# A change to a kernel

A Trainium2 kernel in raw Bass. Each change is traced through the code before it is run; then its result is given, and at the end why.

## The inputs

From the reference program:

~~~python
D_MODEL = 1024
BATCH = 1
SEQ = 256
DEPTH = 2
CHUNK = 64
N_MIXERS = 4
N_A = len(range(0, DEPTH, N_MIXERS))
N_B = len(range(1, DEPTH, N_MIXERS))
N_C = len(range(2, DEPTH, N_MIXERS))
N_D = len(range(3, DEPTH, N_MIXERS))
EPS = 1e-6
Q_BLOCK = 128
MLA_HEADS = 16
MLA_NOPE = 64
MLA_ROPE = 32
MLA_QK = MLA_NOPE + MLA_ROPE
MLA_V = 64
MLA_Q_RANK = 384
MLA_KV_RANK = 256
ROPE_BASE = 10000.0
ML_HEADS = 4
ML_QK = D_MODEL // 8
ML_V = D_MODEL // 4
GATE_CAP = 15.0
GLA_HEADS = 4
GLA_K = D_MODEL // 8
GLA_V = D_MODEL // 4
GLA_GATE_RANK = 16
GLA_TAU = 16.0
CONV_WIDTH = 31
D_FF = 4 * D_MODEL
N_A_LAYERS = DEPTH // 2
N_B_LAYERS = DEPTH - N_A_LAYERS
D_FF_2 = 2816
CONV_WIDTH_2 = 3
N_HEADS = 16
N_KV_GROUPS = 4
HEADS_PER_GROUP = N_HEADS // N_KV_GROUPS
HEAD_DIM = D_MODEL // N_HEADS
N_BRANCH = 3
CMP_BLOCK = 32
CMP_STRIDE = 16
CMP_HIDDEN = 2 * HEAD_DIM
SLC_BLOCK = 64
N_SELECT = 16
WINDOW = 512
N_BUCKETS = 32
MAX_EXACT = N_BUCKETS // 2
MAX_DISTANCE = 4096
NEG = -1e30
def setup_inputs(seed=0):
    out = dict(first_inputs(seed))
    for name, value in second_inputs(seed + 1).items():
        if name != "x":
            out[name + "_2"] = value
    return out
def setup_inputs(seed=0):
    import zlib
    import numpy as np
    out = dict(_drawn_inputs(seed))
    spreads = {}
    factors = {'norm_mix': 2.83,
     'mla_q_norm': 8.0,
     'mla_kv_norm': 8.0,
     'mla_q_gain': 8.0,
     'mla_k_gain': 8.0,
     'mlstm_head_norm': 6.938,
     'ffn1_norm_2': 8.0,
     'mix_norm_2': 3.63,
     'ffn2_norm_2': 21.486,
     'attn_q_norm_2': 27.336,
     'kv_norm_2': 26.603,
     'k_norm_2': 23.448,
     'cmp_pe_k_2': 106.845,
     'cmp_pe_v_2': 199.555,
     'rel_bias_2': 29.062}
    for name, (base, spread) in spreads.items():
        noise = np.random.default_rng([zlib.crc32(name.encode()), seed]).standard_normal(out[name].shape)
        drawn = base * np.exp(spread * noise) if base else spread * noise
        out[name] = __import__('jax').numpy.asarray(drawn.astype(out[name].dtype))
    for name, factor in factors.items():
        out[name] = (out[name] * factor).astype(out[name].dtype)
    return out
~~~

## The kernel

This version passes the check below. Parts that the changes do not touch are left out, as marked.

~~~python
from contextlib import ExitStack
import numpy as np
import concourse.bass as bass
from concourse import mybir
F32 = mybir.dt.float32
F32R = mybir.dt.float32r
ACT = mybir.ActivationFunctionType
ALU = mybir.AluOpType
AX_X = mybir.AxisListType.X
P = 128
S = 256
TB = S // P
D = 1024
KD = D // P
BLK = 8
TILE = BLK * P
RING = 4
BANK = 512
# ... lines 19 to 21 left out
H, NOPE, ROPE, VD = 16, 64, 32, 64
# ... lines 23 to 31 left out
G, HG, DH = 4, 4, 64
NC, CSTRIDE, CBLOCK = 15, 16, 32
# ... lines 34 to 44 left out
TILE0, OUT0 = {}, {}
# ... lines 46 to 59 left out
COPIES = 16
CONST = {}
# ... lines 62 to 92 left out
    for tb in range(TB):
# ... lines 94 to 96 left out
def build(nc, x_in, tiles, vecs, rows, consts, rel_bias, w1c_k, w1c_v, w2c_k, w2c_v, y_out):
    ctx = ExitStack()
    with ctx:
        def sb(name, shape, dt=F32):
            return ctx.enter_context(nc.sbuf_tensor(name, shape, dt))
        def sem(name):
            return ctx.enter_context(nc.semaphore(name))
        raw = [sb(f"raw{s}", [P, TILE]) for s in range(RING)]
# ... lines 105 to 113 stand in the diff
        sil = [sb(f"sil{s}", [P, S]) for s in range(2)]
        vec = sb("vec", [P, N_VEC])
        row = sb("row", [P, N_ROW])
        con = sb("con", [P, N_CONST])
        ones = sb("ones", [P, P])
        eps = sb("eps", [P, 1])
        std = sb("std", [P, 64])
        rstd = sb("rstd", [P, 64])
        ssq = sb("ssq", [P, S])
# ... lines 123 to 137 stand in the diff
        def part(at, n):
            return arena[:, at:at + n]
        psum = ctx.enter_context(nc.psum_tensor("psum", [P, 8 * BANK], F32))
        def bank(b, a=0, z=BANK, p=slice(None)):
            return psum[p, b * BANK + a:b * BANK + z]
# ... lines 143 to 145 left out
        ident = const("ident", 0, P)
# ... lines 147 to 150 left out
        out_read = sem("out_read")
# ... lines 152 to 159 left out
        xhi_ready, xs_ready = sem("xhi_ready"), sem("xs_ready")
# ... lines 161 to 166 left out
        bias_done, bias_out, bias_in = sem("bias_done"), sem("bias_out"), sem("bias_in")
        head_sq, head_sum, head_std = sem("head_sq"), sem("head_sum"), sem("head_std")
        head_k, a_mask, a_rope = sem("head_k"), sem("a_mask"), sem("a_rope")
        a_keys, pool_step = sem("a_keys"), sem("pool_step")
        a_st, a_turn, a_qkT, a_s, a_max, a_exp = (sem(f"a_{n}") for n in ("st", "turn", "qkT", "s", "max", "exp"))
        a_pT, a_pTs, a_pv, a_o = (sem(f"a_{n}") for n in ("pT", "pTs", "pv", "o"))
        o_turn = {n: sem(f"turn_{n}") for n in ("o_a", "o_m", "o_n")}
        m_gates, m_tanh, m_rows, m_at, m_cols, m_floor, m_bcd, m_st, m_logw, m_exp, m_ptd = (
            sem(f"m_{n}") for n in ("gates", "tanh", "rows", "at", "cols", "floor", "bcd", "st", "logw", "exp", "ptd"))
        m_one_, m_num, m_hd, m_sqd, m_stdd, m_gated = (sem(f"m_{n}") for n in ("one", "num", "hd", "sqd", "stdd", "gated"))
# ... lines 177 to 185 stand in the diff
        SCALED = ["down_0", "down_1", "out_0", "out_1", "out_2", "out_3"]
        for name, _, outs in STAGES:
# ... lines 188 to 194 left out
        POOL_TILES = [(TILE0["uq"], TILE0["wo_a"] + RING), (TILE0["mgate"] + RING, TILE0["wo_m"] + RING), (TILE0["ngate"] + RING, TILE0["wo_n"] + RING)]
# ... lines 196 to 214 left out
        HEAD_SQ = [(k_tok[:, tb * 1024:(tb + 1) * 1024], NOPE, 2 * H + tb * H) for tb in range(TB)] + [(kr_tok, ROPE, 4 * H)]
# ... lines 216 to 275 left out
        no_tok = part(2048, TB * D)
        n_gate = part(4096, TB * 3 * H)
        n_sq = part(4224, TB * 512)
        n_r = part(6272, TB * H)
# ... lines 280 to 294 stand in the diff
        TO_COLUMNS = ["mix_0", "cq", "mix_1", "kvn", "mid_1"]
# ... lines 296 to 302 left out
        XS0, n_xs = {}, 0
        for name in ["mix_0", "cq", "o_a", "ffn_0", "mix_1", "o_m", "ffn_1", "pre_0", "mid_0", "post_0", "kvn", "pre_1", "mid_1",
                     "o_n", "post_1"]:
            XS0[name] = n_xs
# ... lines 307 to 312 stand in the diff
            return t[:, k * 2 * S + S:(k + 1) * 2 * S]
        bias_dram = nc.dram_tensor("bias_dram", (H, COPIES, 2 * S), F32, kind="Internal").ap()
        block = ctx.enter_context(nc.Block())
# ... lines 316 to 341 left out
        def _(pool):
# ... lines 343 to 347 left out
            def take_lo(s, t):
                pool.wait_ge(hi_ready, t + 1)
                pool.tensor_tensor(w_lo[s][:, :], raw[s][:, :], w_hi[s][:, :].bitcast(F32), ALU.subtract).then_inc(lo_ready, 1)
            def stage(h, first):
                def cols(t, size):
# ... lines 353 to 375 left out
            for t in range(TILE0["wo_a"], POOL_TILES[0][1]):
                take_lo(t % RING, t)
            pool.wait_ge(lo_ready, POOL_TILES[1][0])
# ... lines 379 to 395 stand in the diff
                if isinstance(q, int) and t + RING * q >= N_TILES:
                    return
                s = t % RING
                act.wait_ge(tile_loaded[s], (q + (t // RING + 1)) * 16)
                if t >= RING:
                    act.wait_ge(tile_done, q * RING + (t + 1 - RING))
                act.activation(w_hi[s][:, :], raw[s][:, :], ACT.Copy).then_inc(hi_ready, 1)
            def root(name):
# ... lines 404 to 415 left out
            def residual_one(name):
# ... lines 417 to 494 left out
            def mla():
# ... lines 496 to 509 left out
                def squares(n):
                    src = HEAD_SQ[n][0]
# ... lines 512 to 535 left out
                def exps(i, u):
                    act.wait_ge(a_max, i * 4 + (u + 1))
                    for tb, (a, z) in enumerate([(0, P), (P, 3 * P)]):
                        act.activation(prob[u % 2][:, a:z], bank(score_bank[u % 2], a, z), ACT.Exp, scale=at(rstd, i * 4 + (tb * H + u), 1),
                                       bias=nmx[u][:, tb:tb + 1], accum_out=rsum[u][:, tb:tb + 1]).then_inc(a_exp, 1)
# ... lines 541 to 548 left out
                act.activation(std[:, 0:2 * H], ss[:, 0:2 * H], ACT.Sqrt, bias=eps[:, 0:1], scale=1.0 / QK).then_inc(head_std, 1)
# ... lines 550 to 553 left out
                heads_loop(act, lambda i, u: ahead(turned, i, u, 3), lambda i, u: ahead(probs_turned, i, u, 1),
                           lambda i, u: ahead(exps, i, u, 2))
                out_hi("o_a")
# ... lines 557 to 563 stand in the diff
                used("mgate", 2)
# ... lines 565 to 569 left out
                act.activation(m_nb, m_tf, ACT.Exp, scale=-GATE_CAP).then_inc(m_tanh, 1)
# ... lines 571 to 576 left out
                def exps(h):
                    act.wait_ge(m_logw, h + 1)
                    act.activation(m_w[h], m_w[h], ACT.Exp).then_inc(m_exp, 1)
# ... lines 580 to 589 left out
                def gates(g):
                    for tb in range(TB):
                        o = OUT0["mo"] + 2 * g + tb
                        act.wait_ge(tile_done, TILE0["mo"] + 4 * g + 4)
                        act.wait_ge(out_read, o)
                        act.activation(m_o[:, tb * D + g * 512:tb * D + (g + 1) * 512], bank(o % 4), ACT.Sigmoid,
                                       scale=rstd[:, tb:tb + 1]).then_inc(out_read, 1)
# ... lines 597 to 638 left out
            def nsa():
# ... lines 640 to 644 left out
                def gates():
                    act.wait_ge(n_gturn, 1)
                    act.wait_ge(n_root, 1)
                    for tb in range(TB):
                        ins = act.activation(n_gate[:, tb * 3 * H:(tb + 1) * 3 * H], bank(7, tb * 3 * H, (tb + 1) * 3 * H), ACT.Exp,
# ... lines 650 to 664 stand in the diff
                        act.activation(n_qTa[:, (2 * g + b) * 512:(2 * g + b + 1) * 512], bank(4 + b), ACT.Copy).then_inc(n_qTd, 1)
                def compressed_exps(g):
                    act.wait_ge(n_clog, g + 1)
# ... lines 668 to 716 stand in the diff
            for k in range(KD):
# ... lines 718 to 760 left out
        def _(dve):
# ... lines 762 to 766 left out
            def take_lo(t, q=0):
                if isinstance(q, int) and t + RING * q >= N_TILES:
                    return
                s = t % RING
                if isinstance(q, int) and t + RING * q in (first for first, _ in DVE_TILES if first):
                    dve.wait_ge(lo_ready, t + RING * q)
                dve.wait_ge(hi_ready, q * RING + (t + 1))
                dve.tensor_tensor(w_lo[s][:, :], raw[s][:, :], hi_of(w_hi[s][:, :]), ALU.subtract).then_inc(lo_ready, 1)
# ... lines 775 to 806 left out
            def token_major(name, outs, dst, tiles_, col=0):
                for o in range(outs):
# ... lines 809 to 812 left out
                    src = bank((OUT0[name] + o) % 4)
                    if len(d.shape) == 3:
                        src = src.rearrange("p (n d) -> p n d", d=DH)
# ... lines 816 to 931 left out
                    steps.base, steps.n = 0, start + 16 * (KD // 4)
# ... lines 933 to 939 stand in the diff
                plain("dq", 3, lambda o: cqf[:, o * S:(o + 1) * S], lo=True)
# ... lines 941 to 951 left out
                at_ = CONST["onehot"]
                for j in range(2):
                    dve.tensor_copy(qkT[j][QK:QK + TB, :], con[QK:QK + TB, at_:at_ + 2 * S]).then_inc(a_mask, 1)
                def head_sums(n):
                    src, d, first = HEAD_SQ[n]
# ... lines 957 to 1009 left out
                def outputs(i, u):
                    dve.wait_ge(a_exp, i * 8 + 2 * (u + 1))
                    then(dve.reciprocal(rinv[u], rsum[u]))
                    dve.wait_ge(a_pv, i * 4 + (u + 1))
                    for tb in range(TB):
                        col = tb * P + u % 2 * VD
                        ins = dve.tensor_scalar(at(o_tok, i * (4 * VD) + (tb * H * VD + u * VD), VD), bank(6 + u % 2, col, col + VD),
                                                rinv[u][:, tb:tb + 1], None, ALU.mult)
                    ins.then_inc(a_o, 1)
# ... lines 1019 to 1030 left out
            def mlstm():
# ... lines 1032 to 1065 left out
                def values(g):
                    v4 = m_v.rearrange("p (t h c) -> p t h c", t=TB, h=MH)
                    for tb in range(TB):
                        dve.wait_ge(tile_done, TILE0["mv"] + 4 * g + 4)
                        dve.tensor_scalar(v4[:, tb, 2 * g:2 * g + 2, 0:MV], bank((OUT0["mv"] + 2 * g + tb) % 4).rearrange("p (h c) -> p h c", h=2),
                                          rstd[:, tb:tb + 1], None, ALU.mult).then_inc(out_read, 1)
# ... lines 1072 to 1139 left out
                then(dve.tensor_tensor(gains, gains, row[:, ROW["nq"]:ROW["nq"] + DH].unsqueeze(1).to_broadcast([P, 2, DH]), ALU.mult))
# ... lines 1141 to 1145 left out
            def keys_turned():
                dve.wait_ge(c_kt, 1)
                for b in range(2):
                    dve.tensor_copy(kT[:, b * 512:(b + 1) * 512], bank(6 + b)).then_inc(c_kT, 1)
# ... lines 1150 to 1154 left out
            def compressed():
                dve.wait_ge(c_kcstdd, 1)
# ... lines 1157 to 1162 stand in the diff
                    out, keys_, rms = (t[rows, :].rearrange("p (g e c) -> p g e c", g=2, e=2)[:, :, e, :]
                                       for t in (kcT, bank(6, 0, G * NC), c_kcr))
                    ins = dve.scalar_tensor_tensor(out=out, in0=keys_, scalar=vec[rows, g:g + 1], in1=rms, op0=ALU.mult, op1=ALU.mult)
# ... lines 1166 to 1172 stand in the diff
                gate4 = n_gate.rearrange("p (t h b) -> p t h b", t=TB, b=3)
# ... lines 1174 to 1180 stand in the diff
                    then(dve.reciprocal(n_gate, n_gate))
                def evacuate(g):
                    for tb in range(TB):
                        dve.wait_ge(tile_done, TILE0["nq"] + 4 * g + 4)
                        dve.tensor_scalar(nq_tok[:, tb * D + g * 512:tb * D + (g + 1) * 512], bank((OUT0["nq"] + 2 * g + tb) % 4),
                                          n_nr8[:, tb:tb + 1], None, ALU.mult).then_inc(out_read, 1)
                def query_sums(g):
                    for tb in range(TB):
                        dve.wait_ge(n_sqd, 2 * g + tb + 1)
                        dve.tensor_reduce(n_ss[:, 16 * g + 8 * tb:16 * g + 8 * tb + 8],
                                          n_sq[:, tb * 512:(tb + 1) * 512].rearrange("p (n d) -> p n d", d=DH), AX_X, ALU.add).then_inc(n_sum, 1)
                def query_scales(g):
                    dve.wait_ge(n_std_, g + 1)
                    then(dve.reciprocal(n_r[:, 16 * g:16 * g + 16], std[:, 32 + 16 * g:32 + 16 * g + 16]))
                    for tb in range(TB):
                        q = nq_tok[:, tb * D + g * 512:tb * D + (g + 1) * 512].rearrange("p (n d) -> p n d", d=DH)
# ... lines 1197 to 1206 stand in the diff
                                                ALU.add)
                    then(ins)
                    for tb, (cl, c, _) in enumerate(views):
                        ins = dve.tensor_reduce(cmx3[:, tb, 8 * g:8 * g + 8], cl, AX_X, ALU.min)
                    then(ins)
# ... lines 1212 to 1217 stand in the diff
                    for tb, c in enumerate((NC0, NC)):
                        ins = dve.tensor_reduce(crs3[:, tb, mine], cl3[tb][:, mine, 0:c], AX_X, ALU.add)
                    then(ins)
                    then(dve.reciprocal(crs3[:, :, mine], crs3[:, :, mine]))
# ... lines 1222 to 1243 stand in the diff
                def outputs(k, e):
                    h = 2 * k + e
                    dve.wait_ge(n_pv, h + 1)
# ... lines 1247 to 1251 left out
                    if h >= 4:
                        dve.wait_ge(n_added, h - 3)
                    dve.tensor_tensor(n_br[h % 4].rearrange("p (n d) -> p n d", d=DH), pv[:, :, 0:DH],
                                      sc.unsqueeze(2).to_broadcast([P, 4, DH]), ALU.mult).then_inc(n_od, 1)
                narrow("ngate", 3 * H)
# ... lines 1257 to 1286 stand in the diff
                rest_x(lo_part(xs, k), x[:, k * S:(k + 1) * S], vec[:, g:g + 1], hi_part(xs, k), k + 1)
# ... lines 1288 to 1329 left out
        def _(pe):
# ... lines 1331 to 1416 left out
            def residual_one(name, src, ready, between=None):
# ... lines 1418 to 1462 left out
                return ins
# ... lines 1464 to 1473 stand in the diff
                feature("dkv", 2, "mix_0")
# ... lines 1475 to 1478 left out
                token_major("uk", 2, KKV, KQ, "cq", os_, "cq", {0: lambda: turn_narrow("kr", ROPE).then_inc(a_rope, 1)})
                token_major("uq", 3, KQ, 0, "cq", os_)
                token_major("uv", 2, KKV, KQ, None, os_)
                def turn(i, u):
# ... lines 1483 to 1486 left out
                    for n, src in enumerate((q_st, k_st)):
                        src = src[u // 2].rearrange("p (t h d) -> p t h d", t=TB, h=2)
                        for tb in range(TB):
                            at_ = (n * TB + tb) * P
                            ins = pe.transpose(bank(turn_bank[u % 2], at_, at_ + P, slice(0, QK)), src[:, tb, u % 2, :], ident)
                    ins.then_inc(a_turn, 1)
                def scores(i, u):
                    pe.wait_ge(a_qkT, i * 4 + (u + 1))
                    if not (isinstance(i, int) and 4 * i + u < 2):
                        pe.wait_ge(a_exp, i * 8 + 2 * (u - 1))
                    qk, b = qkT[u % 2][0:QK + TB, :], score_bank[u % 2]
                    pe.matmul(bank(b, 0, P), qk[:, 0:P], qk[:, S:S + P], start=True, stop=True)
                    pe.matmul(bank(b, P, 3 * P), qk[:, P:S], qk[:, S:2 * S], start=True, stop=True).then_inc(a_s, 1)
                def turn_probs(i, u):
                    pe.wait_ge(a_exp, i * 8 + 2 * (u + 1))
                    if not (isinstance(i, int) and 4 * i + u < 2):
                        pe.wait_ge(a_pTs, i * 4 + (u - 1))
                    for n in range(3):
                        ins = pe.transpose(bank(4 + u % 2, n * P, (n + 1) * P), prob[u % 2][:, n * P:(n + 1) * P], ident)
                    ins.then_inc(a_pT, 1)
                def values(i, u):
# ... lines 1508 to 1527 left out
            def mlstm():
# ... lines 1529 to 1535 left out
                def scores(h):
# ... lines 1537 to 1585 left out
            def compressed():
                pe.wait_ge(c_gelu, 1)
                pe.wait_ge(c_kT, 2)
                pe.matmul(bank(6, 0, G * NC), w2c[0], c_hid[0], start=True, stop=True).then_inc(c_kc, 1)
                pe.wait_ge(c_gelu, 2)
                pe.matmul(bank(7, 0, DH, slice(0, G * NC)), c_hid[1], w2c[1][:, 0:DH], start=True, stop=True).then_inc(c_vcd, 1)
            def compressed_sums():
                pe.wait_ge(c_kcsqd, 1)
                pe.matmul(bank(5, 64, 64 + G * NC), const("blockdiag", 0, P), c_kcsq, start=True, stop=True).then_inc(c_kcss, 1)
            def nsa():
# ... lines 1596 to 1657 stand in the diff
                        ins.then_inc(n_pT, 1)
                def values(k, e):
                    h, w = 2 * k + e, (2 * k + e) % G
                    pe.wait_ge(n_pTd, 2 * h + 2)
                    if k:
# ... lines 1663 to 1709 stand in the diff
            residual_one("wo_a", os_, after(xs_ready, XS0["o_a"]), turn_others("o_a", o_tok, (a_o, H)))
# ... lines 1711 to 1724 left out
            nsa_kv()
# ... lines 1726 to 1732 stand in the diff
    k, m = w.shape[0] // P, w.shape[1] // P
# ... lines 1734 to 1750 left out
def kernel(**inputs):
# ... lines 1752 to 1798 left out
    rows = np.concatenate([a["mla_q_gain"][0], a["mla_k_gain"][0], a["attn_q_norm_2"][0], a["k_norm_2"][1], a["k_norm_2"][2]])
# ... lines 1800 to 1811 left out
~~~

## The check

Each version is built for the chip and then run in the instruction-level simulator with its race detector on. The run must end, and the outputs must be finite and agree with the reference within bounds. A version can fail by a data race, a semaphore race, a deadlock, NaN or inf, wrong values, a read of memory that it has not written, or a refusal by the build. The simulator fills memory that was never written with NaN and refuses most reads of bytes that still belong to an earlier tile.

## Change 1, to the kernel above

~~~diff
--- before.py
+++ after.py
@@ -105,9 +105,6 @@
         w_hi = [sb(f"w_hi{s}", [P, TILE], F32R) for s in range(RING)]
         w_lo = [sb(f"w_lo{s}", [P, TILE], F32R) for s in range(RING)]
         x = sb("x", [P, KD * S])
-        with nc.sbuf_tensor("w1c_all", [P, 2 * 16 * P], F32) as w1c_all:
-            pass
-        xs = sb("xs", [P, KD * 2 * S], F32R)
         half = [sb(f"half{s}", [P, S]) for s in range(4)]
         fsum = [sb(f"fsum{s}", [P, S]) for s in range(4)]
         sq = [sb(f"sq{s}", [P, S]) for s in range(4)]
@@ -123,15 +120,18 @@
         stdb = sb("stdb", [P, S])
         rb = sb("rb", [P, S])
         rs = sb("rs", [P, S])
-        with nc.sbuf_tensor("os", [P, KD * 2 * S], F32R) as os_:
-            pass
-        bias = sb("bias", [P, H * S])
         relb = sb("relb", [BUCKETS + 1, H])
         bias_row = sb("bias_row", [H, 2 * S])
         kT = sb("kT", [P, 4 * S])
         vtok = sb("vtok", [P, TB * 2 * G * (DH + 1) + P - DH - 1])
         kcT = sb("kcT", [P, G * NC])
-        vc = sb("vc", [G * NC, G * DH])
+        vc = sb("vc", [P, G * DH])
+        with nc.sbuf_tensor("os", [P, KD * 2 * S], F32R) as os_:
+            pass
+        bias = sb("bias", [P, H * S])
+        with nc.sbuf_tensor("w1c_all", [P, 2 * 16 * P], F32) as w1c_all:
+            pass
+        xs = sb("xs", [P, KD * 2 * S], F32R)
         with nc.sbuf_tensor("hs", [P, FF1 * 2 * S], F32R) as hs:
             pass
         arena = sb("arena", [P, FF1 * 2 * S])
@@ -177,9 +177,8 @@
         c_loaded, c_sqd, c_sum, c_std, c_bias, c_gelu, c_kc, c_kcsqd, c_kcss, c_kcstdd = (
             sem(f"c_{n}") for n in ("loaded", "sqd", "sum", "std", "bias", "gelu", "kc", "kcsqd", "kcss", "kcstdd"))
         c_kn, c_kt, c_kT, c_hd, c_vcd, c_end = (sem(f"c_{n}") for n in ("kn", "kt", "kT", "hd", "vcd", "end"))
-        n_gturn, n_sqd, n_sum, n_std_, n_root, n_scaled, n_turn, n_qTd, n_cs, n_clog, n_cexp, n_cT, n_cTs, n_cpv, n_co = (
-            sem(f"n_{n}") for n in ("gturn", "sqd", "sum", "std", "root", "scaled", "turn", "qTd", "cs", "clog", "cexp", "cT", "cTs",
-                                    "cpv", "co"))
+        n_gturn, n_sqd, n_sum, n_std_, n_root, n_scaled, n_turn, n_qTd, n_clog, n_cexp, n_cTs, n_co = (
+            sem(f"n_{n}") for n in ("gturn", "sqd", "sum", "std", "root", "scaled", "turn", "qTd", "clog", "cexp", "cTs", "co"))
         n_s, n_log, n_exp, n_pT, n_pTd, n_pv, n_od, n_added, n_oo = (
             sem(f"n_{n}") for n in ("s", "log", "exp", "pT", "pTd", "pv", "od", "added", "oo"))
         half0, hid0, sil0, n_half, n_hid, n_sil = {}, {}, {}, 0, 0, 0
@@ -280,15 +279,15 @@
         n_ss = part(6304, TB * H)
         n_qTa = part(6336, 2 * D)
         n_br = [part(14720 + S * j, S) for j in range(4)]
-        n_sum2 = [part(15744 + P * j, P) for j in range(2)]
         n_nr, n_nr8 = (part(16000 + 32 * j, TB) for j in range(2))
-        n_l = [part(8896 + 768 * j, 768) for j in range(2)]
+        n_l = [w1c_all[:, 768 * j:768 * (j + 1)] for j in range(4)]
+        n_oc = w1c_all[:, 3072:3072 + TB * 512]
         n_p = [part(10432 + 768 * j, 768) for j in range(2)]
-        n_pTs = [part(11968 + 768 * j, 768) for j in range(2)]
+        n_pTs = [part(11968 + 768 * j, 768) for j in range(2)] + [part(8896 + 768 * j, 768) for j in range(2)]
         n_mn, n_ri, n_sc = ([part(13504 + 16 * j + 4 * w, 4) for w in range(4)] for j in range(3))
         n_cl = [part(13568 + H * NC * tb, H * NC) for tb in range(TB)]
         n_cmx, n_crs, n_csc = (part(14048 + TB * H * j, TB * H) for j in range(3))
-        n_cpT = arena[0:G * NC, 14144:14144 + 2 * S]
+        n_cpT = part(14144, 2 * S)
         NORMS = ["mix_0", "cq", "ffn_0", "mix_1", "ffn_1", "pre_0", "mid_0", "post_0", "kvn", "mid_1", "post_1"]
         NEXT = dict(zip(RES, NORMS[2:]))
         TO_ROWS = [n for n in NORMS if n not in ("cq", "mid_1")]
@@ -307,6 +306,12 @@
             n_xs += KQ + KKV if name == "cq" else KD
         SQ0 = {"mix_0": 0, "cq": KD} | {name: KD + 1 + KD * j for j, name in enumerate(RES)}
         vtok3 = vtok[:, 0:TB * 2 * G * (DH + 1)].rearrange("p (n c) -> p n c", c=DH + 1)
+        PAIRS = H // 2
+        n_bank = [(OUT0["nq"] + j) % 4 for j in range(4)]
+        SIDE = 384
+        o_bank = [(OUT0["wo_n"] + 2) % 4, (OUT0["wo_n"] + 3) % 4, 4, 5, 6, 7, 4, 5]
+        def out_bank(name, k):
+            return o_bank[k] if name == "o_n" else 5 + k % 3
         def hi_part(t, k):
             return t[:, k * 2 * S:k * 2 * S + S]
         def lo_part(t, k):
@@ -379,17 +384,26 @@
             for t in range(*POOL_TILES[1]):
                 take_lo(t % RING, t)
             pool.wait_ge(lo_ready, POOL_TILES[2][0])
-            for t in range(*POOL_TILES[2]):
+            for t in range(POOL_TILES[2][0], POOL_TILES[2][1] - 1):
                 take_lo(t % RING, t)
             no4 = no_tok.rearrange("p (t h d) -> p t h d", t=TB, h=H)
-            for h in range(H):
-                both = n_sum2[h % 2].rearrange("p (t d) -> p t d", t=TB)
+            oc4 = n_oc.rearrange("p (t h d) -> p t h d", t=TB, h=H // 2)
+            def branches(h):
                 br = n_br[h % 4].rearrange("p (t b d) -> p t b d", t=TB, b=2)
                 pool.wait_ge(n_od, h + 1)
-                pool.tensor_tensor(both, br[:, :, 0, :], br[:, :, 1, :], ALU.add).then_inc(n_added, 1)
-                pool.wait_ge(n_co, 1 + h // 8)
-                pool.wait_ge(n_added, h + 1)
-                pool.tensor_tensor(no4[:, :, h, :], both, no4[:, :, h, :], ALU.add).then_inc(n_oo, 1)
+                pool.tensor_tensor(no4[:, :, h, :], br[:, :, 0, :], br[:, :, 1, :], ALU.add).then_inc(n_added, 1)
+            def with_compressed(k):
+                mine, theirs = no4[:, :, 2 * k:2 * k + 2, :], oc4[:, :, 2 * (k % 4):2 * (k % 4) + 2, :]
+                pool.wait_ge(n_co, 2 * (1 + k // 4))
+                pool.wait_ge(n_added, 2 * k + 2)
+                pool.tensor_tensor(mine, mine, theirs, ALU.add).then_inc(n_oo, 1)
+            for k in range(PAIRS):
+                if k == 1:
+                    take_lo((POOL_TILES[2][1] - 1) % RING, POOL_TILES[2][1] - 1)
+                branches(2 * k)
+                branches(2 * k + 1)
+                for done in {2: (0, 1, 2), 3: (3,), 6: (4, 5, 6), 7: (7,)}.get(k, ()):
+                    with_compressed(done)
         @block.scalar
         def _(act):
             def split(t, q=0):
@@ -557,7 +571,7 @@
             def out_hi(name, chunks=range(KD), gain=None):
                 for k in chunks:
                     act.wait_ge(o_turn[name], k + 1)
-                    act.activation(hi_part(os_, k), bank(5 + k % 3, 0, S), ACT.Copy,
+                    act.activation(hi_part(os_, k), bank(out_bank(name, k), 0, S), ACT.Copy,
                                    scale=1.0 if gain is None else vec[:, gain + k:gain + k + 1]).then_inc(xhi_ready, 1)
             def mlstm():
                 root("mix_1")
@@ -650,15 +664,16 @@
                                              scale=n_nr[:, tb:tb + 1])
                     ins.then_inc(n_gates, 1)
                 def squares(g):
-                    act.wait_ge(out_read, OUT0["nq"] + 2 * g + 2)
                     if g:
                         act.wait_ge(n_sum, 2)
                     for tb in range(TB):
+                        act.wait_ge(out_read, OUT0["nq"] + 2 * g + tb + 1)
                         act.activation(n_sq[:, tb * 512:(tb + 1) * 512], nq_tok[:, tb * D + g * 512:tb * D + (g + 1) * 512],
                                        ACT.Square).then_inc(n_sqd, 1)
                 def roots(g):
                     act.wait_ge(n_sum, 2 * g + 2)
-                    act.activation(std[:, 32 + 16 * g:32 + 16 * g + 16], n_ss[:, 16 * g:16 * g + 16], ACT.Sqrt, bias=eps[:, 0:1])                       .then_inc(n_std_, 1)
+                    act.activation(std[:, 32 + 16 * g:32 + 16 * g + 16], n_ss[:, 16 * g:16 * g + 16], ACT.Sqrt, bias=eps[:, 0:1])\
+                       .then_inc(n_std_, 1)
                 def queries_turned(g):
                     act.wait_ge(n_turn, g + 1)
                     for b in range(2):
@@ -668,49 +683,50 @@
                     for tb, c in enumerate((NC0, NC)):
                         cl = n_cl[tb].rearrange("p (h c) -> p h c", h=H)[:, 8 * g:8 * g + 8, 0:c]
                         act.activation(cl, cl, ACT.Exp, scale=-1.0).then_inc(n_cexp, 1)
-                def compressed_turned(g):
-                    act.wait_ge(n_cT, g + 1)
-                    for tb in range(TB):
-                        act.activation(n_cpT[:, tb * S:(tb + 1) * S], bank(4 + tb, 0, S, slice(0, G * NC)), ACT.Copy).then_inc(n_cTs, 1)
                 def exps(k, e):
                     h = 2 * k + e
+                    logs = n_l[h % 4]
                     act.wait_ge(n_log, h + 1)
                     if k:
                         act.wait_ge(n_pT, 2 * (h - 2) + 2)
                     for tb, (a, z) in enumerate([(0, P), (P, 3 * P)]):
                         for br in range(2):
                             m = 2 * tb + br
-                            ins = act.activation(n_p[e][:, br * 384 + a:br * 384 + z], n_l[e][:, br * 384 + a:br * 384 + z], ACT.Exp,
+                            ins = act.activation(n_p[e][:, br * 384 + a:br * 384 + z], logs[:, br * 384 + a:br * 384 + z], ACT.Exp,
                                                  scale=-1.0, bias=n_mn[h % 4][:, m:m + 1])
                     ins.then_inc(n_exp, 1)
                 def probs_turned(k, e):
                     h = 2 * k + e
-                    if k:
-                        act.wait_ge(n_pv, h - 1)
+                    if k >= 2:
+                        act.wait_ge(n_pv, h - 3)
                     for br in range(2):
                         act.wait_ge(n_pT, 2 * h + br + 1)
-                        act.activation(n_pTs[e][:, br * 384:(br + 1) * 384], bank(4 + br, 0, 384), ACT.Copy).then_inc(n_pTd, 1)
+                        act.activation(n_pTs[h % 4][:, br * 384:(br + 1) * 384], bank(4 + br, 0, 384), ACT.Copy).then_inc(n_pTd, 1)
                 squares(0)
                 roots(0)
                 split(t0 + 4 + RING)
                 queries_turned(0)
-                for t in range(t0 + 5, t0 + 8):
-                    split(t + RING)
+                split(t0 + 5 + RING)
                 squares(1)
                 roots(1)
-                for k in range(H // 2):
-                    exps(k, 0)
-                    if k == 0:
-                        gates()
-                    exps(k, 1)
-                    if k in (0, 4):
-                        compressed_exps(k // 4)
+                act.preload_act_table(ACT.Exp)
+                exps(0, 0)
+                gates()
+                compressed_exps(0)
+                exps(0, 1)
+                for k in range(PAIRS):
+                    if k == 2:
+                        queries_turned(1)
                     probs_turned(k, 0)
+                    if k + 1 < PAIRS:
+                        exps(k + 1, 0)
                     probs_turned(k, 1)
-                    if k == 0:
-                        queries_turned(1)
-                    if k in (1, 4):
-                        compressed_turned(k // 4)
+                    if k == 3:
+                        compressed_exps(1)
+                    if k + 1 < PAIRS:
+                        exps(k + 1, 1)
+                    if k < 2:
+                        split(t0 + 6 + k + RING)
                 out_hi("o_n")
             act.wait_ge(vec_loaded, 16)
             act.wait_ge(const_ready, 3)
@@ -933,7 +949,7 @@
             def out_lo(name, chunks=range(KD), gain=None):
                 for k in chunks:
                     dve.wait_ge(xhi_ready, XS0[name] + k + 1)
-                    dve.scalar_tensor_tensor(out=lo_part(os_, k), in0=bank(5 + k % 3, 0, S),
+                    dve.scalar_tensor_tensor(out=lo_part(os_, k), in0=bank(out_bank(name, k), 0, S),
                                              scalar=1.0 if gain is None else vec[:, gain + k:gain + k + 1],
                                              in1=hi_of(hi_part(os_, k)), op0=ALU.mult, op1=ALU.subtract).then_inc(xs_ready, 1)
             def mla():
@@ -1157,6 +1173,7 @@
                 then(dve.reciprocal(c_kcr, c_kcstd))
                 g = VEC["kc_norm"]
                 then(dve.tensor_tensor(vec[:, g:g + 1], vec[:, g:g + 1], vec[:, VEC["nq_norm"]:VEC["nq_norm"] + 1], ALU.mult))
+                dve.memset(vc[:, :], 0.0)
                 then(dve.memset(kcT[:, :], 0.0))
                 for e in range(2):
                     rows = slice(e * DH, (e + 1) * DH)
@@ -1166,7 +1183,7 @@
                 ins.then_inc(c_end, 1)
                 dve.wait_ge(c_vcd, 1)
                 n = G * NC
-                dve.tensor_tensor(vc[:, :].rearrange("p (g d) -> p g d", g=G),
+                dve.tensor_tensor(vc[0:n, :].rearrange("p (g d) -> p g d", g=G),
                                   bank(7, 0, DH, slice(0, n)).unsqueeze(1).to_broadcast([n, G, DH]),
                                   const("groups", 0, G, slice(0, n)).unsqueeze(2).to_broadcast([n, G, DH]), ALU.mult).then_inc(c_end, 1)
             def nsa():
@@ -1174,7 +1191,6 @@
                 b4 = bias[:, :].rearrange("p (h a b) -> p h a b", h=H, b=CSTRIDE)
                 cl3 = [n_cl[tb].rearrange("p (h c) -> p h c", h=H) for tb in range(TB)]
                 cmx3, crs3, csc3 = (t.rearrange("p (t h) -> p t h", t=TB) for t in (n_cmx, n_crs, n_csc))
-                no4 = no_tok.rearrange("p (t h d) -> p t h d", t=TB, h=H)
                 def gates():
                     dve.wait_ge(n_gates, 1)
                     then(dve.tensor_scalar(n_gate, n_gate, 1.0, None, ALU.add))
@@ -1197,10 +1213,9 @@
                         r = n_r[:, 16 * g + 8 * tb:16 * g + 8 * tb + 8]
                         dve.tensor_tensor(q, q, r.unsqueeze(2).to_broadcast([P, 8, DH]), ALU.mult).then_inc(n_scaled, 1)
                 def compressed_logits(g):
-                    dve.wait_ge(n_cs, g + 1)
                     views = [(cl3[tb][:, 8 * g:8 * g + 8, 0:c], c, first) for tb, (c, first) in enumerate(((NC0, 9), (NC, 1)))]
                     for tb, (cl, c, first) in enumerate(views):
-                        raw_ = bank(6, tb * P, (tb + 1) * P).rearrange("p (j x) -> p j x", j=4)[:, :, 0:2 * NC]
+                        raw_ = bank(n_bank[2 + tb], SIDE, BANK).rearrange("p (j x) -> p j x", j=4)[:, :, 0:2 * NC]
                         ins = dve.tensor_tensor(cl.rearrange("p (j e) c -> p j e c", e=2),
                                                 raw_.rearrange("p j (e c) -> p j e c", e=2)[:, :, :, 0:c],
                                                 b4[:, 8 * g:8 * g + 8, first:first + c, CSTRIDE - 1].rearrange("p (j e) c -> p j e c", e=2),
@@ -1212,6 +1227,9 @@
                     for tb, (cl, c, _) in enumerate(views):
                         ins = dve.tensor_tensor(cl, cl, cmx3[:, tb, 8 * g:8 * g + 8].unsqueeze(2).to_broadcast([P, 8, c]), ALU.subtract)
                     ins.then_inc(n_clog, 1)
+                def compressed_turned(g):
+                    src = psum[0:G * NC, 0:4 * BANK].rearrange("p (b c) -> p b c", b=4)[:, :, SIDE:]
+                    dve.tensor_copy(n_cpT[0:G * NC, :].rearrange("p (b c) -> p b c", b=4), src).then_inc(n_cTs, 1)
                 def compressed_scales(g):
                     dve.wait_ge(n_cexp, 2 * g + 2)
                     mine = slice(8 * g, 8 * g + 8)
@@ -1222,22 +1240,23 @@
                     then(dve.tensor_tensor(csc3[:, :, mine], crs3[:, :, mine], gate4[:, :, mine, 0], ALU.mult))
                     valid = const("valid", 0, TB).unsqueeze(2).to_broadcast([P, TB, 8])
                     then(dve.tensor_tensor(csc3[:, :, mine], csc3[:, :, mine], valid, ALU.mult))
-                def compressed_outputs(g):
-                    dve.wait_ge(n_cpv, g + 1)
-                    for tb in range(TB):
-                        ins = dve.tensor_tensor(no4[:, tb, 8 * g:8 * g + 8], bank(6 + tb).rearrange("p (h d) -> p h d", d=DH),
-                                                csc3[:, tb, 8 * g:8 * g + 8].unsqueeze(2).to_broadcast([P, 8, DH]), ALU.mult)
-                    ins.then_inc(n_co, 1)
+                def compressed_outputs(g, tb):
+                    if g:
+                        dve.wait_ge(n_oo, 4)
+                    src = psum[:, 0:4 * BANK].rearrange("p (b c) -> p b c", b=4)[:, :, SIDE:].rearrange("p b (e d) -> p b e d", e=2)
+                    dve.tensor_tensor(n_oc[:, tb * 512:(tb + 1) * 512].rearrange("p (b e d) -> p b e d", b=4, e=2), src,
+                                      csc3[:, tb, 8 * g:8 * g + 8].rearrange("p (b e) -> p b e", b=4).unsqueeze(3).to_broadcast([P, 4, 2, DH]),
+                                      ALU.mult).then_inc(n_co, 1)
                 def logits(k, e):
                     h = 2 * k + e
-                    dve.wait_ge(n_s, k + 1)
-                    if k:
-                        dve.wait_ge(n_exp, h - 1)
+                    dve.wait_ge(n_s, h + 1)
+                    if k >= 2:
+                        dve.wait_ge(n_exp, h - 3)
                     for tb, (a, z) in enumerate([(0, P), (P, 3 * P)]):
                         table = bias[:, h * S + (P if tb == 0 else 0):(h + 1) * S]
                         for br in range(2):
                             m = 2 * tb + br
-                            ins = dve.tensor_tensor_reduce(out=n_l[e][:, br * 384 + a:br * 384 + z], in0=bank(2 * e + br, a, z), in1=table,
+                            ins = dve.tensor_tensor_reduce(out=n_l[h % 4][:, br * 384 + a:br * 384 + z], in0=bank(n_bank[2 * e + br], a, z), in1=table,
                                                            scale=1.0, scalar=3.0e38, op0=ALU.add, op1=ALU.min,
                                                            accum_out=n_mn[h % 4][:, m:m + 1])
                     ins.then_inc(n_log, 1)
@@ -1257,30 +1276,42 @@
                 dve.tensor_scalar(n_nr, rstd[:, 0:TB], -1.0, None, ALU.mult).then_inc(n_root, 1)
                 then(dve.tensor_scalar(n_nr8, rstd[:, 0:TB], -DH ** -0.5, None, ALU.mult))
                 dve.memset(n_cl[0], 0.0)
+                dve.memset(n_cpT, 0.0)
                 evacuate(0)
                 query_sums(0)
                 query_scales(0)
-                dve.wait_ge(bias_in, 16 * (P // COPIES))
-                compressed_logits(0)
                 evacuate(1)
                 query_sums(1)
+                dve.wait_ge(bias_in, 16 * (P // COPIES))
                 logits(0, 0)
+                dve.wait_ge(n_s, 2)
+                compressed_logits(0)
                 logits(0, 1)
+                gates()
                 query_scales(1)
-                gates()
-                for k in range(H // 2):
-                    if k + 1 < H // 2:
+                for k in range(PAIRS):
+                    if k + 1 < PAIRS:
                         logits(k + 1, 0)
+                        dve.wait_ge(n_s, 2 * k + 4)
+                        g, step = divmod(k + 1, 4)
+                        if step == 0:
+                            compressed_logits(g)
+                        if step == 1:
+                            compressed_turned(g)
+                        if step >= 2:
+                            compressed_outputs(g, step - 2)
+                    if k:
+                        outputs(k - 1, 0)
+                    if k + 1 < PAIRS:
                         logits(k + 1, 1)
-                    if k in (2, 5):
-                        compressed_outputs(k // 4)
-                    outputs(k, 0)
-                    outputs(k, 1)
-                    if k == 3:
-                        compressed_logits(1)
-                    if k in (1, 4):
+                    if k:
+                        outputs(k - 1, 1)
+                    if k % 4 == 0:
                         compressed_scales(k // 4)
-                out_lo("o_n")
+                out_lo("o_n", range(2))
+                outputs(PAIRS - 1, 0)
+                outputs(PAIRS - 1, 1)
+                out_lo("o_n", range(2, KD))
             dve.wait_ge(vec_loaded, 16)
             for k in range(KD):
                 g = VEC["mix_0"] + k
@@ -1464,10 +1495,14 @@
             def turn_outputs(name, src, ready, chunks=range(KD)):
                 pe.wait_ge(*ready)
                 for k in chunks:
-                    if k >= 3:
+                    if name == "o_n":
+                        pe.wait_ge(n_oo, k + 1)
+                        if k >= 4:
+                            pe.wait_ge(*((n_od, 11 + k) if k < 6 else (xs_ready, XS0[name] + k - 3)))
+                    elif k >= 3:
                         pe.wait_ge(xs_ready, XS0[name] + k - 2)
                     for tb in range(TB):
-                        ins = pe.transpose(bank(5 + k % 3, tb * P, (tb + 1) * P), src[:, tb * D + k * P:tb * D + (k + 1) * P], ident)
+                        ins = pe.transpose(bank(out_bank(name, k), tb * P, (tb + 1) * P), src[:, tb * D + k * P:tb * D + (k + 1) * P], ident)
                     ins.then_inc(o_turn[name], 1)
             def mla():
                 feature("dq", 3, "mix_0", norm_="mix_0", norm_at=1)
@@ -1596,62 +1631,59 @@
                 def turn_queries(g):
                     pe.wait_ge(n_scaled, 2 * g + 2)
                     if g:
-                        pe.wait_ge(n_pTd, 4)
+                        pe.wait_ge(n_pTd, 8)
                     for j in range(4):
                         for tb in range(TB):
                             col = j % 2 * S + tb * P
                             ins = pe.transpose(bank(4 + j // 2, col, col + P), nq_tok[:, tb * D + (4 * g + j) * P:][:, 0:P], ident)
                     ins.then_inc(n_turn, 1)
                 def compressed_scores(g):
-                    pe.wait_ge(n_qTd, 2 * g + 2)
-                    if g:
-                        pe.wait_ge(n_co, 1)
-                        pe.wait_ge(n_od, 7)
                     for j in range(4):
                         for tb in range(TB):
                             at_ = (4 * g + j) * S + tb * P
-                            ins = pe.matmul(bank(6, tb * P + j * 32, tb * P + j * 32 + 2 * NC), n_qTa[:, at_:at_ + P],
-                                            kcT[:, j % 2 * 2 * NC:(j % 2 + 1) * 2 * NC], start=True, stop=True)
-                    ins.then_inc(n_cs, 1)
+                            pe.matmul(bank(n_bank[2 + tb], SIDE + j * 32, SIDE + j * 32 + 2 * NC), n_qTa[:, at_:at_ + P],
+                                      kcT[:, j % 2 * 2 * NC:(j % 2 + 1) * 2 * NC], start=True, stop=True)
                 def compressed_turn(g):
                     pe.wait_ge(n_cexp, 2 * g + 2)
-                    pe.wait_ge(n_qTd, 2 * g + 2)
-                    pe.wait_ge(n_pTd, 20 if g else 8)
                     for tb in range(TB):
                         for j in range(2):
                             cols = (2 * g + j) * G * NC
-                            ins = pe.transpose(bank(4 + tb, j * P, (j + 1) * P, slice(0, G * NC)), n_cl[tb][:, cols:cols + G * NC], ident)
-                    ins.then_inc(n_cT, 1)
-                def compressed_values(g):
-                    pe.wait_ge(n_cTs, 2 * g + 2)
-                    pe.wait_ge(n_od, 10 if g else 4)
-                    for tb in range(TB):
-                        for j in range(2):
-                            ins = pe.matmul(bank(6 + tb, j * S, (j + 1) * S), n_cpT[:, tb * S + j * P:tb * S + (j + 1) * P], vc[:, :],
-                                            start=True, stop=True)
-                    ins.then_inc(n_cpv, 1)
+                            pe.transpose(bank(2 * tb + j, SIDE, BANK, slice(0, G * NC)), n_cl[tb][:, cols:cols + G * NC], ident)
+                def compressed_values(g, tb):
+                    pe.wait_ge(n_cTs, g + 1)
+                    for b in range(4):
+                        pe.matmul(bank(b, SIDE, BANK), n_cpT[:, tb * S + b // 2 * P:tb * S + (b // 2 + 1) * P],
+                                  vc[:, b % 2 * P:(b % 2 + 1) * P], start=True, stop=True)
+                def score(k, e, br, q0, q1, k1, at_):
+                    rows = slice(e * DH, (e + 1) * DH)
+                    key0 = (br * 2 + k % 2) * S
+                    return pe.matmul(bank(n_bank[2 * e + br], at_, at_ + k1), n_qTa[rows, k * S + q0:k * S + q1],
+                                     kT[rows, key0:key0 + k1], start=True, stop=True)
+                BLOCKS = [(br, *block) for br in range(2) for block in ((0, P, P, 0), (P, S, S, P))]
                 def scores(k):
-                    pe.wait_ge(n_qTd, 2 if k < 4 else 4)
-                    if k:
-                        pe.wait_ge(n_log, 2 * k)
-                    for br in range(2):
-                        for q0, q1, k1, at_ in ((0, P, P, 0), (P, S, S, P)):
-                            for e in range(2):
-                                rows = slice(e * DH, (e + 1) * DH)
-                                key0 = (br * 2 + k % 2) * S
-                                ins = pe.matmul(bank(2 * e + br, at_, at_ + k1), n_qTa[rows, k * S + q0:k * S + q1],
-                                                kT[rows, key0:key0 + k1], start=True, stop=True)
-                    ins.then_inc(n_s, 1)
+                    if k == PAIRS // 2:
+                        pe.wait_ge(n_qTd, 4)
+                    pe.wait_ge(n_log, 2 * k)
+                    g, step = divmod(k, 4)
+                    if step == 0:
+                        compressed_scores(g)
+                    if step == 1:
+                        compressed_turn(g)
+                    if step >= 2:
+                        compressed_values(g, step - 2)
+                    for block in BLOCKS:
+                        for e in range(2):
+                            ins = score(k, e, *block)
+                            if block == BLOCKS[-1]:
+                                ins.then_inc(n_s, 1)
                 def turn_probs(k, e):
                     h = 2 * k + e
                     pe.wait_ge(n_exp, h + 1)
                     for br in range(2):
                         if h:
                             pe.wait_ge(n_pTd, 2 * h + br - 1)
-                        if h == 2:
+                        if h == 4:
                             pe.wait_ge(n_qTd, 4)
-                        if h in (4, 10):
-                            pe.wait_ge(n_cTs, 2 if h == 4 else 4)
                         for n in range(3):
                             col = br * 384 + n * P
                             ins = pe.transpose(bank(4 + br, n * P, (n + 1) * P), n_p[e][:, col:col + P], ident)
@@ -1663,47 +1695,57 @@
                         pe.wait_ge(n_od, h - 1)
                     if h == 1:
                         pe.wait_ge(n_gates, 1)
-                    if h == 8:
-                        pe.wait_ge(n_clog, 2)
-                    if k in (2, 5):
-                        pe.wait_ge(n_co, 1 + k // 4)
                     for tb, blocks in enumerate((((0, 0),), ((1, 0), (2, 1)))):
                         for br in range(2):
                             at_ = (2 * tb + br) * P
                             for n, (block, sb_) in enumerate(blocks):
                                 first_v = ((sb_ * 2 + br) * G + w) * (DH + 1)
-                                ins = pe.matmul(bank(6 + e, at_, at_ + P), n_pTs[e][:, br * 384 + block * P:br * 384 + (block + 1) * P],
+                                ins = pe.matmul(bank(6 + e, at_, at_ + P), n_pTs[h % 4][:, br * 384 + block * P:br * 384 + (block + 1) * P],
                                                 vtok[:, first_v:first_v + P], start=n == 0, stop=n == len(blocks) - 1)
                     ins.then_inc(n_pv, 1)
                 feature("ngate", 1, "mid_1", norm_="mid_1")
                 pe.wait_ge(c_end, 2)
                 token_major("nq", 2, KD, between={3: lambda: turn_narrow("ngate", 3 * H).then_inc(n_gturn, 1),
-                                                  12: lambda: turn_queries(0), 14: lambda: compressed_scores(0)})
+                                                  13: lambda: turn_queries(0)})
+                pe.wait_ge(n_qTd, 2)
+                for block in BLOCKS:
+                    ins = score(0, 0, *block)
+                ins.then_inc(n_s, 1)
                 pe.wait_ge(out_read, OUT0["nq"] + 4)
-                scores(0)
-                for k in range(H // 2):
-                    turn_probs(k, 0)
-                    if k + 1 < H // 2:
+                compressed_scores(0)
+                for block in BLOCKS:
+                    ins = score(0, 1, *block)
+                ins.then_inc(n_s, 1)
+                warm(12, 6)
+                for k in range(PAIRS):
+                    if k == 0:
+                        turn_probs(0, 0)
+                    if k + 1 < PAIRS:
                         scores(k + 1)
+                    if k == 2:
+                        turn_queries(1)
+                        values(1, 0)
+                    if k:
+                        turn_probs(k, 0)
+                    if k == PAIRS - 1:
+                        turn_outputs("o_n", no_tok, (n_oo, 1), range(2))
+                    if k not in (0, 2):
+                        values(k - 1, 0)
+                    if k == 2:
+                        values(1, 1)
                     turn_probs(k, 1)
-                    if k in (2, 5):
-                        compressed_values(k // 4)
-                    values(k, 0)
-                    values(k, 1)
-                    if k == 0:
-                        turn_queries(1)
-                    if k in (1, 4):
-                        compressed_turn(k // 4)
-                    if k == 3:
-                        compressed_scores(1)
-                turn_outputs("o_n", no_tok, (n_oo, H), range(3))
+                    if k not in (0, 2):
+                        values(k - 1, 1)
+                values(PAIRS - 1, 0)
+                values(PAIRS - 1, 1)
+                turn_outputs("o_n", no_tok, (n_oo, 1), range(2, 4))
             def turn_others(name, src, ready):
                 return {c: lambda c=c: turn_outputs(name, src, ready, [c + 3]) for c in range(KD - 3)}
             def after(event, first):
                 return lambda c: (event, first + c + 1)
-            def warm(n):
+            def warm(n, b=7):
                 for _ in range(n):
-                    pe.matmul(bank(7, 0, P), ones[:, :], ones[:, :], start=True, stop=True)
+                    pe.matmul(bank(b, 0, P), ones[:, :], ones[:, :], start=True, stop=True)
             pe.wait_ge(const_ready, 1)
             warm(16)
             mla()
@@ -1726,7 +1768,7 @@
             feature("glu_2", 2 * FF2, "pre_1", os_, between={3: keys_turned, 8: compress, 11: compressed, 13: compressed_sums})
             residual("out_2", FF2_TILES, FF2, hs, after(hs_ready, hid0["glu_2"]))
             nsa()
-            residual_one("wo_n", os_, after(xs_ready, XS0["o_n"]), turn_others("o_n", no_tok, (n_oo, H)))
+            residual_one("wo_n", os_, after(xs_ready, XS0["o_n"]), {c: lambda c=c: turn_outputs("o_n", no_tok, (n_oo, 1), [c + 4]) for c in range(KD - 4)})
             feature("glu_3", 2 * FF2, "post_1", norm_="post_1")
             residual("out_3", FF2_TILES, FF2, hs, after(hs_ready, hid0["glu_3"]))
 def feature_tiles(w):
~~~

### Trace

1. Hunks in order.
 - SBUF: `w1c_all`/`xs` and `os`/`bias` keep their aliasing and move; `vc` grows to 128 rows.
 - Semaphores `n_cs`, `n_cT`, `n_cpv` go.
 - `n_l` (4 slots) moves into `w1c_all`, and `n_oc` is new there; `n_pTs` gets 4 slots; `n_cpT` gets 128 rows; `n_sum2` goes.
 - New `n_bank`, `SIDE`, `o_bank`, `out_bank`.
 - Pool: last `take_lo` delayed; `branches` and `with_compressed` use `n_added`, `n_co`, `n_oo`.
 - ACT: new order of exps, splits and `queries_turned(1)`; table preload.
 - DVE: `vc` and `n_cpT` memsets; compressed work on columns 384..511 of banks 0-3; outputs lag one pair.
 - PE: scores carry compressed work; `n_s` counts heads; the `o_n` transposes are spread out and start at k=7.

2. Aliased memory. `w1c_all` has 2*16*128 = 4096 columns and `xs` has 8*512 = 4096. `n_l` fills 0..3071 and `n_oc` 3072..4095. Could `logits(0, 0)` overwrite `xs` while nq still reads it? It waits `n_s` 1, attached to a matmul after every nq matmul, and matmuls complete in order. In the arena, slots 2 and 3 of `n_pTs` cover 8896..10431, below `n_p` at 10432. `n_cpT` covers 14144..14655, below `n_br` at 14720.

3. Unwritten rows. G*NC = 60, so `compressed_turned` fills rows 0..59 of `n_cpT`, while the matmul contracts over 128. `dve.memset(n_cpT, 0.0)` and `dve.memset(vc[:, :], 0.0)` supply the other rows of both operands. No NaN enters there.

4. Head indices. Transpose bank 2*tb+j lands at `n_cpT` column tb*256+j*128. `compressed_values` reads tb*S + b//2*P and `vc` half b%2, so bank b holds heads 2b and 2b+1. The scale view `"p (b e)"` agrees, and its three free dims match the form already used in `compressed_logits`.

5. First trips. PE scores head 0 into `n_bank[0]` and `n_bank[1]` after `n_qTd` 2, which implies evacuation of group 0. `out_read` +4 protects banks 2 and 3 of that list. DVE reads the first pair while PE writes the second, then waits `n_s` 2 before the compressed logits. `scores(1)` waits `n_log` 2 and `n_cexp` 2. ACT supplies the latter before `exps(0, 1)`, so no cycle forms. DVE waits `n_s` 4 before `compressed_turned(0)`, which precedes the increment `n_log` 4 that `scores(2)` needs.

6. Middle trips. At PE k=2, `turn_queries(1)` waits `n_pTd` 8, given by ACT in trip k=1; ACT then waits `n_turn` 2, and `turn_probs(2, 0)` waits `n_qTd` 4. `scores(4)` finds `n_qTd` 4. DVE reads `n_s` 9 and 10, then raises `n_clog` 2. ACT raises `n_cexp` 4 after `probs_turned(3, 1)`, which is what `scores(5)` wants. Nothing here waits on its own successor.

7. Slot reuse. `n_l[h % 4]` is guarded by `n_exp` h-3, `n_pTs[h % 4]` by `n_pv` h-3, and `n_p[e]` by `n_pT` 2(h-2)+2. `n_oc` for g=1 waits `n_oo` 4. Pool gives that after head 7's `n_od` 8, raised in DVE trip k=4, and the wait stands in trip k=5. So it is reachable.

8. Delayed tile. Pool's last `take_lo` needs the fourth wo_n tile's hi part, which ACT splits at the end of k=1. DVE first needs `n_added` 1 at head 4, and Pool's `branches(0)` precedes that take. ACT's k=1 depends on no later Pool work.

9. Last trip, banks. In `scores(k)`, `pe.wait_ge(n_log, 2 * k)` is what separates DVE reads of banks 0-3 from the next PE writes. After `scores(7)` at PE k=6 no such wait remains. DVE trip k=6 issues: `logits(7, 0)` (`n_log` 15), wait `n_s` 16, `compressed_outputs(1, 1)` reading columns 384..511 of all four banks, `outputs(5, 0)`, then `logits(7, 1)` reading `n_bank[2]` and `n_bank[3]` (`n_log` 16).

10. PE k=7 issues `turn_probs(7, 0)`, then `turn_outputs("o_n", no_tok, (n_oo, 1), range(2))`. Its targets are `(OUT0["wo_n"] + 2) % 4` and `+ 3`, both among banks 0-3. With nq's four outputs directly before wo_n, these are `n_bank[2]` and `n_bank[3]`; the `OUT0` construction is left out, but the all-bank read conflicts whatever the permutation.

11. Does any wait close the gap? `turn_probs(7, 0)` waits `n_exp` 15, which implies only `n_log` 15. It also waits `n_pTd` 27 and 28, given by `probs_turned(6, 1)`. That follows `exps(7, 0)` on ACT but precedes `exps(7, 1)`, the first ACT instruction to need `n_log` 16. Its own waits are `n_pT` 28 and `n_pv` 10, both earlier PE work. `turn_outputs` adds `n_oo` 1 and 2, which Pool raises in its k=2 trip. The extra waits begin at `if k >= 4`. Nothing orders PE behind `compressed_outputs(1, 1)` or `logits(7, 1)`.

12. Consequence. The transposes write columns 0..255 where head 15's scores may still be unread, and they share a bank and quadrants with the DVE reads. The Trainium skill's PSUM page says a TensorE write against a VectorE read in one bank × quadrant is a collision even on disjoint columns. The time is tight too: after `n_log` 15, ACT runs four short exps while DVE has a 512-element product, one head's outputs and four reductions to do.

13. Other places. Chunks 2 and 3 use banks 4 and 5 after `values(7, 1)` has waited `n_pTd` 32. Chunks 4 and 5 wait `n_od` 15 and 16. Chunks 6 and 7 wait for the lo copies of chunks 2 and 3. `os_` aliases `bias`, but chunks 0 and 1 cover heads 0-3, whose logits are long finished. `warm(12, 6)` writes bank 6 after `c_end` 2 and avoids the gates in bank 7. Whether wo_n's outputs could overwrite chunk 1 in its bank depends on lines of `residual_one` that are left out.

14. Weighing. The start-up order, slot reuse and deadlock candidates hold. The output transposes at k=7 lack an order against DVE's last reads of banks 0-3. A race detector following semaphore order should report this before wrong values are compared. The forecast is a data race in PSUM; the residual doubt is whether the detector needs an actual overlap in time.

Verdict before the run: it fails with a data race (chance of passing: 12 in 100).

### Result

The version failed with a data race.

~~~text
PsumBankConflict: PSUM bank conflict (core 0): PE WRITE(psum) and the earlier DVE READ(psum) both use PSUM bank 1, partitions 0-31, and nothing orders them: the earlier instruction is DVE instruction #1608 and engine PE is only synchronized with DVE instructions through #1599.
Prior Instruction I-6760 : DVE TENSOR_TENSOR_REDUCE_ADD_MIN out=[dt.float32@w1c_all_set+2432:[[4096, 128], [1, 256]], dt.float32@arena_set+13518:[[16384, 128], [1, 1]]] in=[dt.float32@psum_set+640:[[4096, 128], [1, 256]], dt.float32@bias_set+3840:[[4096, 128], [1, 256]], 300000000000000000000000000000000000000, 1] isa_opcode=174 verify=True op_name=TENSOR_TENSOR_REDUCE_ADD_MIN rd1_en=True subdim=0 shape=CustomDveShape.TTSS imm2=0.0 row=1 perf_max=0 stateful=False 
Current Instruction I-14274 :  PE Matmult wait:S[n_oo]>=1 out=[dt.float32@psum_set+512:[[4096, 128], [1, 128]]] in=[dt.float32@con_set:[[1542, 128], [1, 128]], dt.float32@arena_set+2048:[[16384, 128], [1, 128]]] start_tensor_calc=True stop_tensor_calc=True is_transpose=True tile_size=(128, 128) tile_position=(0, 0) 
~~~

## Trying a fix

Step 11 of the trace found it. DVE #1608 reads `n_bank[2]`, bank 1, with head 15's table (`bias_set+3840`); PE, synchronized only through #1599, writes `psum_set+512`, chunk 0's transpose, after `n_oo`. The early `turn_outputs` needs `n_log` at `H`, which also covers `compressed_outputs(1, 1)`.

~~~diff
--- before.py
+++ after.py
@@ -1729,5 +1729,5 @@
                         turn_probs(k, 0)
                     if k == PAIRS - 1:
-                        turn_outputs("o_n", no_tok, (n_oo, 1), range(2))
+                        turn_outputs("o_n", no_tok, (n_log, H), range(2))
                     if k not in (0, 2):
                         values(k - 1, 0)
~~~

`n_log` 16 follows every DVE read of banks 0-3 in this stage, and the per-chunk `n_oo` waits stay inside `turn_outputs`. DVE reaches it after `n_s` 16 and `outputs(5, 0)`, both served by PE at k=6, so no cycle forms. SBUF and semaphore totals are unchanged. The remaining risk is a fault hidden later, in the left-out lines of `residual_one` that reuse the two chunk banks; their rotation likely holds. Chance of passing: 86 in 100.

The patched version passed the check.

The pass confirms that the order was missing and that `n_log` at `H` supplies it; the patched version was not run on a chip. The patch cures the fault. It gives up the overlap of the first two output transposes, and of PE work queued behind them, with DVE's last score reads. The forecast's "follows every DVE read of banks 0-3 in this stage" is false: `out_lo("o_n", range(2))` reads banks 1 and 2 later. Its word on `residual_one` rests on left-out lines.

## Why change 1 failed

The rule is in the message and in the Trainium skill's PSUM page: a TensorE write and a VectorE read may not meet in one bank × quadrant. Before the change the `o_n` transposes waited for `(n_oo, H)` and used banks `5 + k % 3`, outside the score banks. On a chip an overlap raises `PSUM_COLLISION`, and a transpose that comes before the read overwrites unread scores; neither version was run on a chip.

The trace in hindsight. Steps 9 to 11 decided it, and they hold: no wait on banks 0-3 after `scores(7)`, new transposes in two of those banks, and waits before them that imply `n_log` 15 at most. Step 10 rested on the left-out `OUT0`; the message bears out its bank. Step 14's doubt is settled: the checker objects that "nothing orders them". The second unordered read that step 11 named, `compressed_outputs(1, 1)`, is ordered in the patched version too. Step 13's open point about `residual_one` rests on left-out lines; the pass shows no fault there in the simulator.

To carry over. When output transposes are moved ahead of the end of a pipelined loop and into its score banks, trace each wait before the first write to the exact count it implies, and check that this count covers every earlier read of those banks by the other engine, whichever columns it takes.
